# A change to a kernel

A Trainium2 kernel in Tile for eight cores. Each change is traced through the code before it is run; then its result is given, and at the end why.

## The inputs

From the reference program:

~~~python
D_MODEL = 1024
BATCH = 1
SEQ = 512
DEPTH = 2
HEAD_DIM = 64
SWA_HEADS = 6
SWA_KV_HEADS = 2
SWA_GROUP = SWA_HEADS // SWA_KV_HEADS
SWA_WINDOW = 128
DIL_WINDOWS = (128, 512, 2048)
DIL_RATES = (1, 4, 16)
DIL_GROUPS = 3
DIL_HEADS_PER_GROUP = 2
DIL_HEADS = DIL_GROUPS * DIL_HEADS_PER_GROUP
MEM_HEADS = 4
MEM_LEN = 256
N_BUCKETS = 32
MAX_DISTANCE = 2048
SELF_HEADS = SWA_HEADS + DIL_HEADS
FFN_DIM = 2816
BLOCK = 128
N_BRANCH = 3
N_SANDWICH = 6
EPS = 1e-6
A_Q = SWA_HEADS * HEAD_DIM
A_KV = SWA_KV_HEADS * HEAD_DIM
B_W = DIL_HEADS * HEAD_DIM
C_W = MEM_HEADS * HEAD_DIM
P_IN = A_Q + 2 * A_KV + 3 * B_W + C_W
kernel_name = "hybrid_swa_dilated_memory_macaron_block"
_drawn_inputs = setup_float32
def setup_float32(seed: int = 0) -> dict:
    key = jax.random.key(0)
    ks = jax.random.split(key, 20)
    f32 = jnp.float32
    def nrm(k, shape, fan_in):
        return jax.random.normal(k, shape, f32) * (fan_in ** -0.5)
    return {
        "x": jax.random.normal(ks[0], (BATCH, SEQ, D_MODEL), f32),
        "mem": jax.random.normal(ks[1], (BATCH, MEM_LEN, D_MODEL), f32),
        "rel_bias": 0.5 * jax.random.normal(ks[2], (N_BUCKETS, SELF_HEADS), f32),
        "norm_gain": 1.0 + 0.05 * jax.random.normal(ks[3], (DEPTH, N_SANDWICH, D_MODEL), f32),
        "mem_norm_gain": 1.0 + 0.05 * jax.random.normal(ks[4], (DEPTH, D_MODEL), f32),
        "w_ffn1_in": nrm(ks[5], (DEPTH, D_MODEL, 2 * FFN_DIM), D_MODEL),
        "w_ffn1_out": nrm(ks[6], (DEPTH, FFN_DIM, D_MODEL), FFN_DIM),
        "w_in": nrm(ks[7], (DEPTH, D_MODEL, P_IN), D_MODEL),
        "sinks": 0.5 * jax.random.normal(ks[8], (DEPTH, SWA_HEADS), f32),
        "w_mem_kv": nrm(ks[9], (DEPTH, D_MODEL, 2 * C_W), D_MODEL),
        "w_gate": nrm(ks[10], (DEPTH, D_MODEL, N_BRANCH * D_MODEL), D_MODEL),
        "b_gate": 0.01 * jax.random.normal(ks[11], (DEPTH, N_BRANCH, D_MODEL), f32),
        "w_br_a": nrm(ks[12], (DEPTH, A_Q, D_MODEL), A_Q),
        "w_br_b": nrm(ks[13], (DEPTH, B_W, D_MODEL), B_W),
        "w_br_c": nrm(ks[14], (DEPTH, C_W, D_MODEL), C_W),
        "w_o": nrm(ks[15], (DEPTH, D_MODEL, D_MODEL), D_MODEL),
        "w_ffn2_in": nrm(ks[16], (DEPTH, D_MODEL, 2 * FFN_DIM), D_MODEL),
        "w_ffn2_out": nrm(ks[17], (DEPTH, FFN_DIM, D_MODEL), FFN_DIM),
    }
def setup_float32(seed=0):
    import zlib
    import numpy as np
    out = dict(_drawn_inputs(seed))
    spreads = {}
    factors = {'sinks': 5.46, 'b_gate': 8.0}
    for name, (base, spread) in spreads.items():
        noise = np.random.default_rng([zlib.crc32(name.encode()), seed]).standard_normal(out[name].shape)
        drawn = base * np.exp(spread * noise) if base else spread * noise
        out[name] = __import__('jax').numpy.asarray(drawn.astype(out[name].dtype))
    for name, factor in factors.items():
        out[name] = (out[name] * factor).astype(out[name].dtype)
    return out
def setup_inputs():
    return {k: jnp.asarray(v).astype(jnp.bfloat16) for k, v in setup_float32(0).items()}
~~~

## The kernel

This version passes the check below.

~~~python
import numpy as np
from contextlib import ExitStack
from concourse import mybir, bass
BF = mybir.dt.bfloat16
F32 = mybir.dt.float32
ALU = mybir.AluOpType
ACT = mybir.ActivationFunctionType
AX = mybir.AxisListType
EPS = 1e-6
NEG = -1e30
RG = [list(range(8))]
H = 352
MT = [(0, 128), (128, 128), (256, 96)]
DEPTH = 2
TOP, LEN = 511, 1024
def input_shard_spec():
    A = ("core_a", "core_b", "hbm")
    return {
        "w_ffn1_out": (None, A, None),
        "w_ffn2_out": (None, A, None),
        "w_gate": (None, None, A),
        "w_mem_kv": ("core_a", None, ("core_b", "hbm")),
        "mem_norm_gain": ("core_a", None),
    }
def _take(g, n):
    for _ in range(n):
        if next(g, 1) is not None:
            return
        yield
def _bucket(dist):
    max_exact = 16
    d = np.maximum(dist, 1).astype(np.float32)
    large = max_exact + (np.log(d / np.float32(max_exact)) / np.float32(np.log(2048 / max_exact))
                         * np.float32(16)).astype(np.int32)
    large = np.minimum(large, 31)
    return np.where(dist < max_exact, dist, large)
def _onehot(valid):
    oh = np.zeros((33, LEN), np.float32)
    for u in range(LEN):
        d = TOP - u
        if valid(d):
            oh[_bucket(np.array([d]))[0], u] = 1.0
        else:
            oh[32, u] = 1.0
    return oh
def _consts():
    import ml_dtypes
    bf = ml_dtypes.bfloat16
    oh = np.concatenate([
        _onehot(lambda d: 0 <= d <= 127),
        _onehot(lambda d: 0 <= d <= 128),
        _onehot(lambda d: d >= 0 and d % 4 == 0 and d <= 512),
        _onehot(lambda d: d >= 0 and d % 16 == 0 and d <= 2048),
    ], axis=1).astype(bf)
    idx = np.arange(128)
    ident = np.eye(128, dtype=np.float32)
    flip = np.zeros((128, 128), np.float32)
    flip[idx, (idx // 32) * 32 + 31 - idx % 32] = 1.0
    perm = np.zeros((128, 128), np.float32)
    perm[idx, (idx % 4) * 32 + idx // 4] = 1.0
    pair = (idx[:, None] % 32 == idx[None, :] % 32).astype(np.float32) / 1024
    return oh, np.concatenate([ident, flip, perm], axis=1).astype(bf), pair
def kernel(tc, ins, outs):
    nc = tc.nc
    out = outs[0]
    oh_np, id_np, pair_np = _consts()
    oh_d = nc.inline_tensor(oh_np, name="c_onehot")
    id_d = nc.inline_tensor(id_np, name="c_ident")
    pr_d = nc.inline_tensor(pair_np, name="c_pair")
    vec_d = nc.dram_tensor("bias_vecs", [12, LEN], BF)
    pid = nc.sync.partition_id()
    g3, g6 = (pid >= 3), (pid >= 6)
    o_q1 = 128 * pid - 64 * ((pid >= 1) + (pid >= 2)) + 384 * g3 + 768 * g6
    o_q2 = o_q1 + 192 - 128 * g3
    o_kv = 128 * pid + 384 + 512 * (pid >= 1) - 896 * (pid >= 4) + 768 * (pid >= 5)
    o_q1 = o_q1.with_bounds(min_val=0, max_val=1920)
    o_q2 = o_q2.with_bounds(min_val=64, max_val=1984)
    o_kv = o_kv.with_bounds(min_val=384, max_val=1664)
    DEP = mybir.DependencyInfo(mybir.DependencyClass.Sync, mybir.DependencyReason.DATA)
    with ExitStack() as es:
        cp = es.enter_context(tc.sbuf_pool(name="const", bufs=1))
        wp = es.enter_context(tc.sbuf_pool(name="wts", bufs=1))
        fw = es.enter_context(tc.sbuf_pool(name="ffnw", bufs=2))
        xp = es.enter_context(tc.sbuf_pool(name="xchg", bufs=1))
        wk = es.enter_context(tc.sbuf_pool(name="work", bufs=1))
        pp = es.enter_context(tc.psum_pool(name="mm", bufs=3))
        pt = es.enter_context(tc.psum_pool(name="tp", bufs=1))
        def mmt(h, shape=(128, 512), dt=F32):
            return pp.tile(list(shape), dt, name=f"mm{h}", tag=f"mm{h}")
        def tpt(h, shape, dt=BF):
            return pt.tile(list(shape), dt, name=f"tp{h}", tag=f"tp{h}")
        def wt(h, name, shape, dt, bufs=1):
            return wk.tile(list(shape), dt, name=f"{name}{h}", tag=f"{name}{h}", bufs=bufs)
        x, xbs = [], []
        for h in range(2):
            xb = wt(h, "xb", (128, 256), BF)
            src = ins["x"][0, bass.ds(pid * 32 + 256 * h, 32), :].rearrange("t (f c) -> (t f) c", f=4)
            nc.sync.dma_start(out=xb[:], in_=src)
            xbs.append(xb)
        idf = cp.tile([128, 384], BF, name="idf")
        nc.scalar.dma_start(out=idf[:], in_=id_d[:, :])
        ident, flip, perm = idf[:, 0:128], idf[:, 128:256], idf[:, 256:384]
        pairm = cp.tile([128, 128], F32, name="pairm")
        nc.scalar.dma_start(out=pairm[:], in_=pr_d[:, :])
        grow = cp.tile([104, 128], BF, name="grow")
        nc.scalar.dma_start(out=grow[0:96, :], in_=ins["norm_gain"].rearrange("l i (k p) -> (l i k) p", p=128))
        nc.scalar.dma_start(out=grow[96:104, :], in_=ins["mem_norm_gain"].rearrange("l (k p) -> (l k) p", p=128))
        relb = cp.tile([33, 12], BF, name="relb")
        nc.vector.memset(relb[32:33, :], NEG)
        nc.scalar.dma_start(out=relb[0:32, :], in_=ins["rel_bias"][:, :])
        oht = wp.tile([33, 4 * LEN], BF, name="oht")
        nc.scalar.dma_start(out=oht[:], in_=oh_d[:, :])
        warm = cp.tile([128, 1], F32, name="warm")
        nc.vector.memset(warm[:], 0.0)
        nc.scalar.activation(warm[:], warm[:], ACT.Exp)
        pending = []
        def pace(inst, n=1):
            for _ in range(n):
                if pending:
                    d = pending.pop(0)()
                    tc.add_manual_dep(d.ins, inst.ins.name, DEP, reason="pace weight loads")
        def queue_load(o, i):
            pending.append(lambda: nc.sync.dma_start(out=o, in_=i))
        def load_ffn(l, which):
            win, wout = ins[f"w_ffn{which}_in"], ins[f"w_ffn{which}_out"]
            wi = fw.tile([128, 8, 2, H], BF, name="wi", tag="wi")
            src = win[l].rearrange("(k p) (two n) -> p k two n", p=128, two=2)
            for k in range(8):
                queue_load(wi[:, k], src[:, k, :, bass.ds(pid * H, H)])
            wo = fw.tile([128, 3, 1024], BF, name="wo", tag="wo")
            for m, (o, n) in enumerate(MT):
                queue_load(wo[0:n, m, :], wout[l, o:o + n, :])
            return wi, wo
        def load_in(l):
            src = ins["w_in"][l].rearrange("(k p) n -> p k n", p=128)
            tq = wp.tile([128, 8, 2, 64], BF, name="w_q", tag="w_q", bufs=2)
            tk = wp.tile([128, 8, 128], BF, name="w_kv", tag="w_kv", bufs=2)
            for k in range(0, 8, 4):
                queue_load(tk[:, k:k + 4], src[:, k:k + 4, bass.ds(o_kv, 128)])
            for k in range(0, 8, 4):
                for a, o in enumerate((o_q1, o_q2)):
                    queue_load(tq[:, k:k + 4, a], src[:, k:k + 4, bass.ds(o, 64)])
            g = wp.tile([128, 8, 384], BF, name="w_g", tag="w_g", bufs=2)
            src = ins["w_gate"][l].rearrange("(k p) n -> p k n", p=128)
            for k in range(0, 8, 2):
                queue_load(g[:, k:k + 2], src[:, k:k + 2])
            return tk, tq, g
        def load_out(l):
            br = wp.tile([128, 8, 1024], BF, name="w_br", tag="w_br")
            for hh in range(2):
                queue_load(br[64 * hh:64 * hh + 64, 0:3, :],
                           ins["w_br_a"][l, 192 * hh:192 * hh + 192, :].rearrange("(i d) n -> d i n", d=64))
            b = ins["w_br_b"][l].rearrange("(k p) n -> p k n", p=128)
            for k in range(3):
                queue_load(br[:, 3 + k, :], b[:, k])
            b = ins["w_br_c"][l].rearrange("(k p) n -> p k n", p=128)
            for k in range(2):
                queue_load(br[:, 6 + k, :], b[:, k])
            o = wp.tile([128, 8, 1024], BF, name="w_o", tag="w_o")
            src = ins["w_o"][l].rearrange("(k p) n -> p k n", p=128)
            for k in range(8):
                queue_load(o[:, k], src[:, k])
            return br, o
        ffn_w = load_ffn(0, 1)
        while pending:
            pending.pop(0)()
        ones = cp.tile([128, 64], BF, name="ones")
        nc.gpsimd.memset(ones[:], 1.0)
        ones128 = cp.tile([128, 128], BF, name="ones128")
        nc.gpsimd.memset(ones128[:], 1.0)
        mhalf = cp.tile([128, 1], F32, name="mhalf")
        nc.gpsimd.memset(mhalf[:], -0.5)
        Qbs = []
        for h in range(2):
            Qb = cp.tile([128, 8, 2, 32], BF, name=f"Qb{h}")
            nc.gpsimd.memset(Qb[:], 0.0)
            Qbs.append(Qb)
        for h in range(2):
            t = cp.tile([128, 256], F32, name=f"x{h}")
            px = mmt(h, (128, 256))
            nc.tensor.matmul(px[:], lhsT=perm, rhs=xbs[h][:], start=True, stop=True)
            nc.vector.tensor_copy(t[:], px[:])
            x.append(t)
        gps = tpt(0, (128, 104))
        nc.tensor.transpose(gps[:], grow[:], ident[0:104, 0:104])
        gT = cp.tile([128, 104], F32, name="gT")
        nc.vector.tensor_copy(gT[:], gps[:])
        def rstd_of(src, eps, h):
            with tc.high_priority():
                junk = wt(h, "junk", (128, 256), BF)
                ss = wt(h, "ss", (128, 1), F32)
                nc.scalar.activation(junk[:], src, ACT.Square, accum_out=ss[:])
                p = tpt(h, (128, 1), F32)
                nc.tensor.matmul(p[:], lhsT=pairm[:], rhs=ss[:], start=True, stop=True)
                v = wt(h, "var", (128, 1), F32)
                nc.vector.tensor_scalar_add(v[:], p[:], eps)
                r = wt(h, "rstd", (128, 1), F32)
                nc.gpsimd.tensor_tensor(out=r[:], in0=v[:], in1=mhalf[:], op=ALU.pow)
            return r
        def send_h(r, l, i, h):
            hgs = []
            hT = wt(h, "hT", (128, 2, 4, 32), BF)
            c0 = (l * 6 + i) * 8
            with tc.high_priority():
                xn = wt(h, "xn", (128, 256), BF)
                nc.vector.tensor_scalar_mul(xn[:], x[h][:], r[:])
                tp = tpt(h, (128, 2, 128))
                for j in range(2):
                    nc.tensor.transpose(tp[:, j, :], xn[:, 128 * j:128 * j + 128], ident)
                    nc.vector.tensor_tensor(
                        out=hT[:, j], in0=tp[:, j].rearrange("p (f t) -> p f t", f=4),
                        in1=gT[:, c0:c0 + 8].rearrange("p (f j) -> p j f", f=4)[:, j].unsqueeze(2).to_broadcast([128, 4, 32]),
                        op=ALU.mult)
            for j in range(2):
                hg = xp.tile([128, 8, 4, 32], BF, name=f"hg{h}{j}", tag=f"hg{h}{j}")
                exchange([(hg[:], hT[:, j], "repeat", "R p k t -> S p R k t")], 2 * h + j)
                hgs.append(hg)
            return [hgs[k % 2][:, :, k // 2, :] for k in range(8)]
        def exchange(pairs, stream):
            with tc.collective(replica_groups=RG, shared_outs=[p[0] for p in pairs], sems=1, stream=stream) as cc:
                (s,) = cc.sems
                inc = 0
                for (dst, src, kind, pat) in pairs:
                    inc += cc.remote_dma_broadcast_einops(dst, src, remote_sem=s, sizes={"j": 8} if "(j p)" in pat else None, **{kind: pat})
                cc.wait_inc(s, inc, acquire=[p[0] for p in pairs])
        def ffn_in(hg, wts, h, res):
            wi, wo = wts
            hid = wt(h, "hid", (128, 3, 256), BF)
            res["hid"] = hid
            def proj(dst, two, m, ks, first=True):
                o, n = MT[m]
                for k in ks:
                    last = nc.tensor.matmul(dst[0:n], lhsT=wi[:, k, two, o:o + n], rhs=hg[k],
                                            start=(first and k == 0), stop=(k == 7), skip_group_check=True)
                return last
            def glu(pa, pb, n, m0, nm):
                t = wt(h, "glu", (128, 512), F32)
                w = 256 * nm
                nc.scalar.activation(t[0:n, 0:w], pa[0:n, 0:w], ACT.Tanh, scale=0.5)
                nc.vector.scalar_tensor_tensor(out=t[0:n, 0:w], in0=t[0:n, 0:w], scalar=1.0, in1=pa[0:n, 0:w],
                                               op0=ALU.add, op1=ALU.mult)
                nc.vector.tensor_tensor(out=hid[0:n, m0:m0 + nm, :].rearrange("p m t -> p (m t)"), in0=t[0:n, 0:w],
                                        in1=pb[0:n, 0:w], op=ALU.mult)
            EV, OD = range(0, 8, 2), range(1, 8, 2)
            pa, pb = mmt(h), mmt(h)
            for two, p in ((0, pa), (1, pb)):
                for m in range(2):
                    pace(proj(p[:, 256 * m:256 * m + 256], two, m, EV, m == 0))
                yield
            for two, p in ((0, pa), (1, pb)):
                for m in range(2):
                    last = proj(p[:, 256 * m:256 * m + 256], two, m, OD)
                pace(last, 2)
                if two:
                    glu(pa, pb, 128, 0, 2)
                yield
            pa2, pb2 = mmt(h, (128, 256)), mmt(h, (128, 256))
            pace(proj(pa2, 0, 2, [*EV, *OD]))
            yield
            pace(proj(pb2, 1, 2, [*EV, *OD]))
            glu(pa2, pb2, 96, 2, 1)
            yield
        def ffn_out(res, wts, h):
            wi, wo = wts
            hid = res["hid"]
            part = xp.tile([128, 2, 8, 128], BF, name=f"part{h}", tag=f"part{h}")
            res["recv"] = []
            def mms(po, c, sg, ms):
                for m in ms:
                    o, n = MT[m]
                    for s in range(4):
                        t0 = 32 * (4 * sg + s)
                        for f in range(4):
                            last = nc.tensor.matmul(po[32 * f:32 * f + 32, s, :], lhsT=hid[0:n, m, t0:t0 + 32],
                                                    rhs=wo[0:n, m, 256 * f + 128 * c:256 * f + 128 * c + 128],
                                                    start=(m == 0 and s == 0), stop=(m == 2),
                                                    tile_position=(0, 32 * f), skip_group_check=True)
                return last
            def done(po, c, sg):
                if sg:
                    nc.vector.tensor_copy(part[:, c, 4 * sg:4 * sg + 4, :], po[:])
                else:
                    nc.scalar.copy(part[:, c, 4 * sg:4 * sg + 4, :], po[:])
            def send(c):
                recv = xp.tile([128, 8, 128], BF, name=f"recv{h}{c}", tag=f"recv{h}{c}")
                exchange([(recv[:], part[:, c], "rearrange", "R p S c -> S p R c")], 2 * h + c)
                res["recv"].append(recv)
            pos = [mmt(h, (128, 4, 128)) for _ in range(2)]
            for sg in range(2):
                mms(pos[sg], 0, sg, (0, 1))
                yield
            for sg in range(2):
                pace(mms(pos[sg], 0, sg, (2,)))
                done(pos[sg], 0, sg)
            send(0)
            yield
            for sg in range(2):
                po = mmt(h, (128, 4, 128))
                pace(mms(po, 1, sg, (0, 1, 2)))
                done(po, 1, sg)
                if sg == 0:
                    yield
            send(1)
            yield
        def norms(y, l, ii, half, yscale, nxt, h, res):
            r = rstd_of(y, EPS * yscale * yscale, h)
            yield
            with tc.high_priority():
                t = wt(h, "pn", (128, 256), F32)
                nc.vector.scalar_tensor_tensor(out=t[:], in0=y, scalar=r[:], in1=gB[:, l, ii, :],
                                               op0=ALU.mult, op1=ALU.mult)
                nc.vector.scalar_tensor_tensor(out=x[h][:], in0=t[:], scalar=0.5 if half else 1.0, in1=x[h][:],
                                               op0=ALU.mult, op1=ALU.add)
            if nxt is None:
                return
            ln, i = nxt
            r = rstd_of(x[h][:], EPS, h)
            yield
            res["hg"] = send_h(r, ln, i, h)
            yield
        def ffn_post(res, l, which, h, nxt):
            y = mmt(h, (128, 256))
            for c in range(2):
                for r in range(8):
                    nc.tensor.matmul(y[:, 128 * c:128 * c + 128], lhsT=ident, rhs=res["recv"][c][:, r, :],
                                     start=(r == 0), stop=(r == 7), skip_group_check=True)
                if c == 0:
                    yield
            yield from norms(y[:], l, 0 if which == 1 else 2, True, 2.0, nxt, h, res)
        bias = []
        def prep_bias_vecs():
            for ty, (h0, h1) in enumerate(((0, 6), (6, 8), (8, 10), (10, 12))):
                n = h1 - h0
                vs = wt(ty % 2, "bv", (6, LEN), BF)
                for c in range(0, LEN, 512):
                    pv = mmt(1)
                    nc.tensor.matmul(pv[0:n, :], lhsT=relb[:, h0:h1], rhs=oht[:, ty * LEN + c:ty * LEN + c + 512],
                                     start=True, stop=True)
                    nc.scalar.copy(vs[0:n, c:c + 512], pv[0:n, :])
                nc.sync.dma_start(out=vec_d[h0:h1, :], in_=vs[0:n, :])
                yield
        def prep_bias():
            for h in range(2):
                nk = 256 * (h + 1)
                b = cp.tile([128, 3, nk], BF, name=f"bias{h}")
                for part_, (r0, hs, step_) in enumerate(((0, 3, 1), (6, 1, 2))):
                    for a in range(2):
                        base = vec_d[r0 + hs * a, bass.ds(TOP - 31 - 256 * h - pid * 32, nk)]
                        src = bass.AP(base.tensor, base.offset, [[1, 32], [step_ * LEN, 3], [1, nk]])
                        o0 = 64 * part_ + 32 * a
                        nc.sync.dma_start(out=b[o0:o0 + 32, :, :], in_=src)
                bias.append(b)
        memkv = cp.tile([128, 8, 256], BF, name="memkv")
        vcs = []
        def prep_mem():
            scr = wp.tile([128, 7168], BF, name="scr2")
            memT = scr[:, 0:2048].rearrange("p (k m) -> p k m", k=8)
            mkv = scr[:, 2048:3072].rearrange("p (k n) -> p k n", k=8)
            mbs = [scr[:, 3072 + 1024 * mt:4096 + 1024 * mt] for mt in range(2)]
            for mt in range(2):
                nc.sync.dma_start(out=mbs[mt], in_=ins["mem"][0, 128 * mt:128 * mt + 128, :])
            nc.sync.dma_start(out=mkv, in_=ins["w_mem_kv"][0].rearrange("(k p) n -> p k n", p=128))
            yield
            mns = []
            for mt in range(2):
                mn = scr[:, 5120 + 1024 * mt:6144 + 1024 * mt]
                ss = wt(mt, "mss", (128, 1), F32)
                tc.keep_in_program_order(nc.scalar.activation(mn, mbs[mt], ACT.Square, accum_out=ss[:]))
                r = wt(mt, "mr", (128, 1), F32)
                tc.keep_in_program_order(nc.vector.tensor_scalar(out=r[:], in0=ss[:], scalar1=1.0 / 1024, scalar2=EPS,
                                                                 op0=ALU.mult, op1=ALU.add))
                nc.gpsimd.tensor_tensor(out=r[:], in0=r[:], in1=mhalf[:], op=ALU.pow)
                nc.vector.tensor_scalar_mul(mn, mbs[mt], r[:])
                mns.append(mn)
                yield
            for mt in range(2):
                for hf in range(2):
                    tp = tpt(1, (128, 4, 128))
                    for j in range(4):
                        k = 4 * hf + j
                        nc.tensor.transpose(tp[:, j, :], mns[mt][:, 128 * k:128 * k + 128], ident)
                    nc.vector.tensor_tensor(
                        out=memT[:, 4 * hf:4 * hf + 4, 128 * mt:128 * mt + 128], in0=tp[:],
                        in1=gT[:, 96 + 4 * hf:100 + 4 * hf].unsqueeze(2).to_broadcast([128, 4, 128]), op=ALU.mult)
                    yield
            pk = mmt(0, (128, 256))
            for k in range(8):
                nc.tensor.matmul(pk[:], lhsT=mkv[:, k, :], rhs=memT[:, k, :], start=(k == 0), stop=(k == 7))
            ms = wt(1, "ms", (128, 256), BF)
            nc.scalar.copy(ms[:], pk[:])
            exchange([(memkv[:], ms[:], "repeat", "R p c -> S p R c")], 4)
            yield
            for l in range(2):
                vc = cp.tile([128, 2, 256], BF, name=f"vc{l}")
                tp = tpt(1, (128, 2, 256))
                for mt in range(2):
                    for v in range(2):
                        nc.tensor.transpose(tp[:, mt, 128 * v:128 * v + 128], memkv[:, 4 * l + 2 + v, 128 * mt:128 * mt + 128], ident)
                nc.vector.tensor_copy(vc[:], tp[:])
                vcs.append(vc)
                yield
        gB = cp.tile([128, 2, 3, 256], BF, name="gB")
        brow = cp.tile([6, 128], BF, name="brow")
        nsink = cp.tile([64, 6], F32, name="nsink")
        bT = cp.tile([128, 6], F32, name="bT")
        snk = cp.tile([64, 6], BF, name="snk")
        def prep_small():
            ng = ins["norm_gain"]
            for f in range(4):
                base = ng[0, 1, 256 * f:256 * f + 256]
                src = bass.AP(base.tensor, base.offset, [[0, 32], [2048, 6], [1, 256]])
                nc.sync.dma_start(out=gB[32 * f:32 * f + 32].rearrange("p l i c -> p (l i) c"), in_=src)
            for l in range(2):
                nc.sync.dma_start(out=brow[3 * l:3 * l + 3, :],
                                  in_=ins["b_gate"][l].rearrange("i (k p) -> (i k) p", p=128)[bass.ds(pid * 3, 3), :])
            for hh in range(2):
                base = ins["sinks"][0, 3 * hh:3 * hh + 3]
                nc.sync.dma_start(out=snk[32 * hh:32 * hh + 32, :].rearrange("p (l i) -> p l i", l=2),
                                  in_=bass.AP(base.tensor, base.offset, [[0, 32], [6, 2], [1, 3]]))
        def prep_bT():
            tc.keep_in_program_order(nc.vector.tensor_scalar_mul(nsink[:], snk[:], -1.0))
            bps = tpt(1, (128, 6))
            nc.tensor.transpose(bps[:], brow[:], ident[0:6, 0:6])
            nc.vector.tensor_scalar_mul(bT[:], bps[:], 0.5)
        KV = xp.tile([128, 2, 8, 256], BF, name="KV")
        Vt = xp.tile([128, 2, 2, 4, 128], BF, name="Vt")
        def mix_kvq(s, h, w_kv, w_q):
            hg = s["hg"]
            kvp, qp = mmt(h, (128, 256)), mmt(h, (128, 256))
            EV, OD = range(0, 8, 2), range(1, 8, 2)
            def kv(ks_):
                for k in ks_:
                    last = nc.tensor.matmul(kvp[:], lhsT=w_kv[:, k, :], rhs=hg[k], start=(k == 0), stop=(k == 7))
                return last
            def q(ks_):
                for k in ks_:
                    last = nc.tensor.matmul(qp[:], lhsT=w_q[:, k].rearrange("p a c -> p (a c)"), rhs=hg[k],
                                            start=(k == 0), stop=(k == 7))
                return last
            pace(kv(EV))
            q(EV)
            yield
            ks, qs = wt(h, "ks", (128, 256), BF), wt(h, "qs", (128, 8, 32), BF)
            kv(OD)
            pace(q(OD))
            with tc.high_priority():
                nc.scalar.copy(ks[:], kvp[:])
                nc.vector.tensor_scalar_mul(qs[:].rearrange("p s t -> p (s t)"), qp[:], 0.125)
            qr = xp.tile([128, 8, 32], BF, name=f"qr{h}", tag=f"qr{h}")
            exchange([(KV[:, h], ks[:], "repeat", "R p c -> S p R c"),
                      (qr[:], qs[:], "rearrange", "R p S t -> S p R t")], 2 * h)
            for hh in range(2):
                nc.vector.tensor_copy(Qbs[h][64 * hh:64 * hh + 64, :, hh, :], qr[64 * hh:64 * hh + 64])
            yield
        def mix_gates(s, l, h, w_g):
            hg = s["hg"]
            gs = wt(h, "gs", (128, 8, 3, 32), BF)
            for j in range(3):
                gp = mmt(h, (128, 256))
                for k in range(8):
                    last = nc.tensor.matmul(gp[:], lhsT=w_g[:, k, 128 * j:128 * j + 128], rhs=hg[k],
                                            start=(k == 0), stop=(k == 7))
                pace(last)
                t = wt(h, "glu", (128, 256), F32)
                nc.scalar.activation(t[:], gp[:], ACT.Tanh, scale=0.5, bias=bT[:, 3 * l + j:3 * l + j + 1])
                nc.vector.tensor_scalar(out=gs[:, :, j, :], in0=t[:].rearrange("p (r t) -> p r t", r=8), scalar1=0.5, scalar2=0.5,
                                        op0=ALU.mult, op1=ALU.add)
                if j < 2:
                    yield
            gr = xp.tile([128, 8, 96], BF, name=f"gr{h}", tag=f"gr{h}")
            exchange([(gr[:], gs[:].rearrange("p s j t -> p s (j t)"), "rearrange", "R p S c -> S p R c")], 2 * h + 1)
            s["gr"] = gr
            yield
        def attention(s, l, h):
            Qb = Qbs[h]
            nh = h + 1
            nk = 256 * nh
            q64 = [Qb[:, pr].rearrange("p a t -> p (a t)") for pr in range(8)]
            vc = vcs[l]
            negm = wt(h, "negm", (128, 4), BF)
            D = wt(h, "D", (128, 4, 128), BF)
            PAIRS = [((i, 0), (3 + i, 1 + i)) for i in range(3)]
            def scores(i):
                sp = mmt(h, (128, nk))
                nc.tensor.matmul(sp[:], lhsT=flip, rhs=bias[h][:, i, :], start=True, stop=False, skip_group_check=True)
                for p_, (qi, kt) in enumerate(PAIRS[i]):
                    last = nc.tensor.matmul(sp[64 * p_:64 * p_ + 64, :], lhsT=q64[qi], rhs=KV[:, 0:nh, kt, :],
                                            start=False, stop=True, tile_position=(0, 64 * p_), skip_group_check=True)
                nc.vector.tensor_reduce(negm[:, i:i + 1], sp[:], axis=AX.X, op=ALU.max, negate=True)
                return last
            def pv(pr, v_of, PT, c0, nt):
                for hh in range(2):
                    for t in range(nt):
                        last = nc.tensor.matmul(od[64 * hh:64 * hh + 64, 32 * pr:32 * pr + 32], lhsT=v_of(t)[:, 64 * hh:64 * hh + 64],
                                                rhs=PT[:, t, c0 + 32 * hh:c0 + 32 * hh + 32], start=(t == 0), stop=(t == nt - 1),
                                                tile_position=(0, 64 * hh), skip_group_check=True)
                return last
            def dens(dcol, cols):
                for hh in range(2):
                    for n_, c in enumerate(cols[hh]):
                        last = nc.tensor.matmul(dn[64 * hh:64 * hh + 64, dcol, :], lhsT=ones[:], rhs=c,
                                                start=(n_ == 0), stop=(n_ == len(cols[hh]) - 1),
                                                tile_position=(0, 64 * hh), skip_group_check=True)
                return last
            for i in range(3):
                pace(scores(i))
                yield
            sm = mmt(h, (128, 256))
            for p_ in range(2):
                nc.tensor.matmul(sm[64 * p_:64 * p_ + 64, :], lhsT=q64[6 + p_], rhs=memkv[:, 4 * l + p_, :],
                                 start=True, stop=True, tile_position=(0, 64 * p_), skip_group_check=True)
            nm = wt(h, "nm", (128, 3), BF)
            nc.vector.tensor_tensor(out=nm[0:64, :], in0=negm[0:64, 0:3], in1=nsink[:, 3 * l:3 * l + 3], op=ALU.min)
            mj = wt(h, "mj", (128, 1), BF)
            nc.vector.tensor_reduce(mj[64:128, :], negm[64:128, 0:3], axis=AX.X, op=ALU.min)
            nc.vector.tensor_copy(nm[64:128, :], mj[64:128, :].to_broadcast([64, 3]))
            for i in range(3):
                nc.vector.tensor_scalar_mul(D[:, i, :], ident, nm[:, i:i + 1])
            nc.vector.tensor_reduce(negm[:, 3:4], sm[:], axis=AX.X, op=ALU.max, negate=True)
            nc.vector.tensor_scalar_mul(D[:, 3, :], ident, negm[:, 3:4])
            vps = tpt(h, (128, 8, 128))
            for t2 in range(2):
                for v in range(4):
                    nc.tensor.transpose(vps[:, 4 * t2 + v, :], KV[:, h, 4 + v, 128 * t2:128 * t2 + 128], ident)
            nc.scalar.copy(Vt[:, h].rearrange("p a v c -> p (a v c)"), vps[:].rearrange("p v c -> p (v c)"))
            yield
            ek = wt(h, "ek", (128, 3), F32)
            nc.gpsimd.memset(ek[64:128, :], 0.0)
            nc.vector.tensor_tensor(out=ek[0:64, :], in0=nm[0:64, :], in1=nsink[:, 3 * l:3 * l + 3], op=ALU.subtract)
            nc.scalar.activation(ek[0:64, :], ek[0:64, :], ACT.Exp)
            Ds = wt(h, "Ds", (128, 3, 64), BF)
            for i in range(3):
                nc.vector.tensor_scalar_mul(Ds[:, i, :], ident[:, 0:64], ek[:, i:i + 1])
            nt = 2 * nh
            PTs = []
            def transposed(i):
                sT = mmt(h, (128, nt, 128))
                for t in range(nt):
                    nc.tensor.matmul(sT[:, t, :], lhsT=bias[h][:, i, 128 * t:128 * t + 128], rhs=flip, start=True, stop=False,
                                     skip_group_check=True)
                    for p_, (qi, kt) in enumerate(PAIRS[i]):
                        nc.tensor.matmul(sT[:, t, 64 * p_:64 * p_ + 64], lhsT=KV[:, t // 2, kt, 128 * (t % 2):128 * (t % 2) + 128],
                                         rhs=q64[qi], start=False, stop=False, skip_group_check=True)
                    last = nc.tensor.matmul(sT[:, t, :], lhsT=ones128[:], rhs=D[:, i, :], start=False, stop=True, skip_group_check=True)
                pace(last)
                PT = wt(h, "PT", (128, 4, 128), BF, bufs=3)
                nc.scalar.activation(PT[:, 0:nt, :], sT[:], ACT.Exp)
                PTs.append(PT)
            def weighted(i):
                PT = PTs[i]
                pv(i, lambda t: Vt[:, t // 2, t % 2, 0, :], PT, 0, nt)
                pace(pv(3 + i, lambda t: Vt[:, t // 2, t % 2, 1 + i, :], PT, 64, nt))
            oT = wt(h, "oT", (128, 8, 32), BF)
            transposed(0)
            yield
            transposed(1)
            yield
            stm = mmt(h, (128, 2, 128))
            for t in range(2):
                nc.tensor.matmul(stm[:, t, :], lhsT=ones128[:], rhs=D[:, 3, :], start=True, stop=False, skip_group_check=True)
                for p_ in range(2):
                    nc.tensor.matmul(stm[:, t, 64 * p_:64 * p_ + 64], lhsT=memkv[:, 4 * l + p_, 128 * t:128 * t + 128],
                                     rhs=q64[6 + p_], start=False, stop=True, skip_group_check=True)
            PTm = wt(h, "PTm", (128, 2, 128), BF)
            nc.scalar.activation(PTm[:], stm[:], ACT.Exp)
            yield
            transposed(2)
            yield
            od = mmt(h, (128, 256))
            o3 = od[:].rearrange("p (a t) -> p a t", a=8)
            weighted(0)
            weighted(1)
            yield
            dn = tpt(h, (128, 6, 32), F32)
            for i in range(3):
                dens(i, [[Ds[:, i, 32 * hh:32 * hh + 32]] + [PTs[i][:, t, 32 * hh:32 * hh + 32] for t in range(nt)] for hh in range(2)])
            dens(3, [[P_[:, t, 64 + 32 * hh:96 + 32 * hh] for P_ in PTs for t in range(nt)] for hh in range(2)])
            for p_ in range(2):
                dens(4 + p_, [[PTm[:, t, 64 * p_ + 32 * hh:64 * p_ + 32 * hh + 32] for t in range(2)] for hh in range(2)])
            rd = wt(h, "rd", (128, 6, 32), F32)
            nc.vector.reciprocal(rd[:], dn[:])
            weighted(2)
            for p_ in range(2):
                pv(6 + p_, lambda t: vc[:, t, 128 * p_:128 * p_ + 128], PTm, 64 * p_, 2)
            nc.vector.tensor_tensor(out=oT[:, 0:3], in0=o3[:, 0:3], in1=rd[:, 0:3], op=ALU.mult)
            nc.vector.tensor_tensor(out=oT[:, 3:6], in0=o3[:, 3:6], in1=rd[:, 3:4].to_broadcast([128, 3, 32]), op=ALU.mult)
            nc.vector.tensor_tensor(out=oT[:, 6:8], in0=o3[:, 6:8], in1=rd[:, 4:6], op=ALU.mult)
            s["oT"] = oT
            yield
        def mix_merge(s, l, h, wts):
            br, wo = wts
            oT, gr = s["oT"], s["gr"]
            g = gr[:].rearrange("p r c -> p (r c)")
            acc = wt(h, "glu", (128, 2, 256), F32)
            for b, (k0, k1) in enumerate(((0, 3), (3, 6), (6, 8))):
                bp = mmt(h, (128, 256))
                for t in range(8):
                    for k in range(k0, k1):
                        last = nc.tensor.matmul(bp[:, 32 * t:32 * t + 32], lhsT=br[:, k, 128 * t:128 * t + 128], rhs=oT[:, k, :],
                                                start=(k == k0), stop=(k == k1 - 1), skip_group_check=True)
                pace(last)
                nc.vector.tensor_tensor(out=acc[:, min(b, 1), :], in0=g[:, 256 * b:256 * b + 256], in1=bp[:], op=ALU.mult)
                if b == 1:
                    nc.vector.tensor_tensor(out=acc[:, 0, :], in0=acc[:, 0, :], in1=acc[:, 1, :], op=ALU.add)
                if b < 2:
                    yield
            mg = wt(h, "mg", (128, 256), BF)
            nc.vector.tensor_tensor(out=mg[:], in0=acc[:, 0, :], in1=acc[:, 1, :], op=ALU.add)
            yield
            y = mmt(h, (128, 256))
            for k in range(8):
                for f in range(4):
                    last = nc.tensor.matmul(y[32 * f:32 * f + 32, :], lhsT=mg[:, 32 * k:32 * k + 32], rhs=wo[:, k, 256 * f:256 * f + 256],
                                            start=(k == 0), stop=(k == 7), tile_position=(0, 32 * f), skip_group_check=True)
            pace(last)
            yield
            yield from norms(y[:], l, 1, False, 1.0, (l, 4), h, s)
        def step(g, n=1):
            for _ in range(n):
                if next(g, 1) is not None:
                    return
        def drain(*gs):
            for g in gs:
                for _ in g:
                    pass
        def weave(pattern, **gs):
            for c in pattern:
                next(gs[c], None)
            drain(*gs.values())
        def flush(left=0):
            while len(pending) > left:
                pending.pop(0)()
        def store(h):
            xo = wt(h, "xn", (128, 256), BF)
            nc.vector.tensor_copy(xo[:], x[h][:])
            xg = xp.tile([128, 8, 256], BF, name=f"xg{h}", tag=f"part{h}")
            exchange([(xg[:], xo[:], "repeat", "R p c -> S p R c")], h)
            o = out[0, 256 * h:256 * h + 256, :].rearrange("(r t) c -> t r c", r=8)
            for f in range(4):
                eng = nc.scalar if f % 2 else nc.sync
                eng.dma_start(out=o[:, :, 256 * f:256 * f + 256], in_=xg[32 * f:32 * f + 32])
        A, B = dict(), dict()
        st = (A, B)
        es.enter_context(tc.manual_schedule(engines={mybir.EngineType.PE}))
        for h in range(2):
            r = rstd_of(x[h][:], EPS, h)
            st[h]["hg"] = send_h(r, 0, 0, h)
        prep_small()
        mem = prep_mem()
        next(mem)
        w_kv, w_q, w_g = load_in(0)
        flush()
        w_out = load_out(0)
        bvec = prep_bias_vecs()
        postB = iter(())
        for l in range(DEPTH):
            fA = ffn_in(A["hg"], ffn_w, 0, A)
            if l == 0:
                weave("afafafaf", f=bvec, a=_take(fA, 4))
            weave("aabababbb", a=fA, b=postB)
            drain(ffn_out(A, ffn_w, 0))
            fB = ffn_in(B["hg"], ffn_w, 1, B)
            pA = ffn_post(A, l, 1, 0, (l, 2))
            if l == 0:
                prep_bias()
                weave("fmfmfmfm", f=_take(fB, 4), m=_take(mem, 4))
            step(fB, 4)
            step(fB); step(pA); step(fB); step(pA)
            oB = ffn_out(B, ffn_w, 1)
            step(oB, 2); step(pA); step(oB)
            if l == 0:
                step(mem, 2)
            step(oB); step(pA); drain(oB); drain(pA)
            if l == 0:
                prep_bT()
                drain(mem)
            flush()
            ffn_w2 = load_ffn(l, 2)
            pB = ffn_post(B, l, 1, 1, (l, 2))
            kA, gA = mix_kvq(A, 0, w_kv, w_q), mix_gates(A, l, 0, w_g)
            step(kA, 2); step(pB, 2); step(gA); step(pB); step(gA)
            aA = attention(A, l, 0)
            step(aA); step(pB); step(aA); step(gA); drain(pB); drain(gA)
            kB = mix_kvq(B, 1, w_kv, w_q)
            weave("aaaakaka", a=_take(aA, 20), k=kB)
            gB_ = mix_gates(B, l, 1, w_g)
            mA = mix_merge(A, l, 0, w_out)
            weave("ggmgmm", g=gB_, m=_take(mA, 3))
            aB = attention(B, l, 1)
            weave("amamaaamam", a=_take(aB, 7), m=mA)
            drain(aB)
            flush()
            if l + 1 < DEPTH:
                nxt = load_ffn(l + 1, 1)
                w_kv, w_q, w_g = load_in(l + 1)
            fA = ffn_in(A["hg"], ffn_w2, 0, A)
            mB = mix_merge(B, l, 1, w_out)
            step(fA, 2); step(mB, 3); step(fA); step(mB); step(fA); step(mB); drain(fA)
            oA = ffn_out(A, ffn_w2, 0)
            step(mB); step(oA); drain(mB); drain(oA)
            if l + 1 < DEPTH:
                w_out = load_out(l + 1)
            fB = ffn_in(B["hg"], ffn_w2, 1, B)
            last_l = l + 1 == DEPTH
            pA = ffn_post(A, l, 2, 0, None if last_l else (l + 1, 0))
            step(fB, 5); step(pA); step(fB); step(pA)
            oB = ffn_out(B, ffn_w2, 1)
            step(oB, 2); step(pA); step(oB, 2); step(pA); drain(oB); drain(pA)
            postB = ffn_post(B, l, 2, 1, None if last_l else (l + 1, 0))
            if last_l:
                store(0)
                drain(postB)
                store(1)
            else:
                ffn_w = nxt
~~~

## The check

Each version is built for the chip and then run in the instruction-level simulator with its race detector on. The run must end, and the outputs must be finite and agree with the reference within bounds. A version can fail by a data race, a semaphore race, a deadlock, NaN or inf, wrong values, a read of memory that it has not written, or a refusal by the build. The simulator fills memory that was never written with NaN and refuses most reads of bytes that still belong to an earlier tile. Tile gives a tile its slot at its first write; tiles of one tag take their slots in the order in which the code first writes them, while other ready work may be reordered; a deadlock over slots is found when the kernel is built.

## Change 1, to the kernel above

~~~diff
--- before.py
+++ after.py
@@ -331,7 +331,7 @@
         def prep_bias_vecs():
             for ty, (h0, h1) in enumerate(((0, 6), (6, 8), (8, 10), (10, 12))):
                 n = h1 - h0
-                vs = wt(ty % 2, "bv", (6, LEN), BF)
+                vs = wt(ty, "bv", (6, LEN), BF)
                 for c in range(0, LEN, 512):
                     pv = mmt(1)
                     nc.tensor.matmul(pv[0:n, :], lhsT=relb[:, h0:h1], rhs=oht[:, ty * LEN + c:ty * LEN + c + 512],
@@ -659,6 +659,8 @@
                 weave("afafafaf", f=bvec, a=_take(fA, 4))
             weave("aabababbb", a=fA, b=postB)
             drain(ffn_out(A, ffn_w, 0))
+            if l == 0:
+                step(mem, 2)
             fB = ffn_in(B["hg"], ffn_w, 1, B)
             pA = ffn_post(A, l, 1, 0, (l, 2))
             if l == 0:
@@ -669,7 +671,7 @@
             oB = ffn_out(B, ffn_w, 1)
             step(oB, 2); step(pA); step(oB)
             if l == 0:
-                step(mem, 2)
+                step(mem)
             step(oB); step(pA); drain(oB); drain(pA)
             if l == 0:
                 prep_bT()
~~~

### Trace

1. Hunk 1: `vs = wt(ty % 2, ...)` becomes `vs = wt(ty, ...)`, so SBUF tags bv0, bv1 become bv0 to bv3, each (6, 1024) bf16. Hunk 2: when l == 0, `step(mem, 2)` is added after `drain(ffn_out(A, ffn_w, 0))`. Hunk 3: the later `step(mem, 2)` becomes `step(mem)`. Hunks 2 and 3 move prep_mem stages, which touch scr2, mss/mr, tp1, mm0, ms1, memkv and stream 4.

2. Hunk 1, data. For ty = 0, 1, 2, 3 two `nc.scalar.copy(vs[0:n, c:c + 512], ...)` write columns 0..511 and 512..1023, and `nc.sync.dma_start(out=vec_d[h0:h1, :], in_=vs[0:n, :])` reads rows 0..n-1 only (n = 6, 2, 2, 2). Every byte read is written. Previously ty = 2 reused the slot of ty = 0; now nothing is reused, so a wait disappears and no hazard replaces it.

3. Hunk 1, space. Does the growth of 2 x 2048 B fit? A short-partition tile still reserves its bytes on every partition, and sizes are padded to 32 B. Pool const: idf 768, pairm 512, grow 256, relb 32, warm 32, ones 128, ones128 256, mhalf 32, Qb 2048, x 2048, gT 416, bias 1536 + 3072, memkv 4096, vc 2048, gB 3072, brow 256, nsink/bT/snk 96: total 20704.

4. Pool wts: oht 8192, w_q 4096, w_kv 4096, w_g 12288, w_br 16384, w_o 16384, scr2 14336: total 75776. Pool ffnw: wi 2 x 11264, wo 2 x 6144: total 34816. Pool xchg: hg 8192, part 8192 (xg shares it), recv 8192, KV 8192, Vt 4096, qr 1024, gr 3072: total 40960.

5. Pool work, per h, without bv and ms: xb 512, junk 512, ss/var/rstd 96, hT 512, xn 512, hid 1536, glu 2048, pn 1024, mss/mr 64, ks 512, qs 512, gs 1536, negm 32, D 1024, nm/mj 64, ek 32, Ds 384, PT 3 x 1024, PTm 512, oT 512, rd 768, mg 512: total 16288. Twice that is 32576, plus ms1 512 gives 33088. With two bv tags: 37184. With four: 41280.

6. Sums: before, 20704 + 75776 + 34816 + 40960 + 37184 = 209440. After: 213536. The Trainium skill's SBUF page gives 224 KiB active minus 16 KiB descriptor scratch on trn2, about 208 KiB = 212992. The old version leaves 3552 B, which agrees with its passing; the new one exceeds the limit by 544 B. Without any padding of the small tiles the total would drop by 580 B to 212956, 36 B under; so the finding depends on the 32 B padding. Constants that the builder may keep for itself would only add to the total.

7. Hunks 2 and 3, stages. prep_mem yields: 1 loads; 2, 3 norms; 4 to 7 transposes; 8 pk and exchange; 9, 10 vc. Old: 1 | 2-5 | 6-7 | 8-10. New: 1 | 2-3 | `_take(mem, 4)` gives 4-7 | `step(mem)` gives 8 | `drain(mem)` gives 9-10. No stage is lost or repeated; all of memT is written before pk reads it.

8. Can the earlier norms stall? Their mbs come from sync DMAs issued at `next(mem)`; the squares go in program order on ScalarE behind ffn_out's copies, and each `tensor_scalar` goes in program order on VectorE and waits on its square. `mhalf` and `gT` are written in the prologue. No cycle appears.

9. Can pk stall PE? mm0 has three slots; pA's y is released by a vector read already issued, and ffn_out A's po tiles are released by copies already issued. pk's slot is freed by `nc.scalar.copy(ms[:], pk[:])`. Each tp1 tile of stages 4-7 is released by its own vector multiply before the next. No slot cycle closes.

10. Stream 4 is used by this exchange alone, and every core issues it at the same place. memkv is read by `nc.tensor.transpose` in stages 9-10, after `cc.wait_inc(s, inc, acquire=...)`. This closes.

11. Weighing: the moved stages keep their dependences. The extra 4096 B of bv pushes the padded SBUF sum past 212992 B, met at build time before anything runs, on every schedule. The margin is narrow, 544 B, which is the remaining doubt. Forecast: the build refuses the kernel for lack of SBUF space.

Verdict before the run: the build refuses it (chance of passing: 24 in 100).

### Result

The version was refused by the build.

~~~text
ValueError: Not enough space for pool "work" with 40.3125 kb per partition, max_allocated=0 in MemoryType.SB. There was 39.625 kb per partition left
Pool allocated at kernel.py:102
~~~

## Trying a fix

Steps 5 and 6 found this. "40.3125 kb" is step 5's 41280 B for pool "work"; "39.625 kb" is 40576 B left. The shortfall is 704 B, where step 6 had 544. A repair must free 704 B; `junk` can reuse the dead `xb` slots.

~~~diff
--- before.py
+++ after.py
@@ -188,5 +188,5 @@
         def rstd_of(src, eps, h):
             with tc.high_priority():
-                junk = wt(h, "junk", (128, 256), BF)
+                junk = wt(h, "xb", (128, 256), BF)
                 ss = wt(h, "ss", (128, 1), F32)
                 nc.scalar.activation(junk[:], src, ACT.Square, accum_out=ss[:])
~~~

Tags junk0 and junk1 vanish, 1024 B in all, so "work" needs 40256 B of 40576 B and 320 B remain. Each `xb` is read last by the `px` matmul, which produces the `x` that the first Square reads, so sharing adds no new ordering and cannot close a cycle. `junk` itself is never read. What the build had hidden is the earlier place of pk and the stream 4 exchange; its slots and waits look sound, so a pass is likely. Chance of passing: 85 in 100.

The patched version passed the check.

The pass confirms that 1024 B fewer in pool "work" is enough and that sharing the `xb` slots raises no race or deadlock in the check; the patched version was not run on a chip. The patch cures the fault: it keeps four bv tags and the moved stages, and gives up no overlap, since the first Square already waits for `px` through `x`.

## Why change 1 failed

The rule that decides, that a pool's tag slots must fit the space left, comes from the message. "work" is the last SBUF pool entered, so it gets what const, wts, ffnw and xchg leave. Before the change `ty % 2` kept the bv tags at two; the pool then needed 37184 B, which fits. The moved `step(mem, 2)` plays no part.

On a chip. The build refuses this version, so no program exists and nothing reaches a chip.

The trace in hindsight. The forecast was right. Steps 3 to 6 decided it, and step 5's total for four bv tags is exact to the byte.

Step 6 is false in its margins. "exceeds the limit by 544 B" is 704 B: the pools before work sum to 172256 B on paper, but 212992 - 40576 leaves 172416 B taken, 160 B that the printed code does not explain. "leaves 3552 B" is 3392 B. "the finding depends on the 32 B padding" does not follow on the message's numbers: unpadded, work needs 40800 B, and 40676 B would be left if the unexplained 160 B stayed as they are. The step did note that the builder's own constants could add. Step 11 repeats the false 544 B as its margin.

The patched version keeps the moved mem stages, and its pass settles steps 7 to 10 for the check.

To carry over. When a change adds a tag to the last SBUF pool entered, as where `ty % 2` becomes `ty`, add the full per-partition size of each new tag times its `bufs`, however few rows it uses, to the pool's total and compare with the space left after all earlier pools.
